# A change to a kernel

A Trainium2 kernel in raw Bass. Each change is traced through the code before it is run; then its result is given, and at the end why.

## The inputs

From the reference program:

~~~python
D_MODEL = 1024
BATCH = 1
SEQ = 512
DEPTH = 1
N_MEM = 256
SC_WIDTH = D_MODEL
SC_KERNEL = 3
CF_WIDTH = D_MODEL
CF_KERNEL = 31
XA_HEADS = 4
XA_HEAD_DIM = D_MODEL // XA_HEADS
PEER_HEADS = 8
PEER_NKEYS = 128
PEER_TOPK = 16
PEER_QDIM = 256
PEER_HALF = PEER_QDIM // 2
PEER_EXPERTS = PEER_NKEYS * PEER_NKEYS
PEER_CHUNK = 128
IN_COLS = 3 * SC_WIDTH + 2 * CF_WIDTH + 2 * D_MODEL
EPS = 1e-6
N_META = 16
D_FF = 2816
RET_HEADS = 4
RET_DK = 256
RET_DV = 512
RET_CHUNK = 128
ATT_HEADS = 8
ATT_DH = 128
IDX_HEADS = 8
IDX_DH = 64
TOPK_MAX = 256
DSA_QBLOCK = 32
ROPE_THETA = 10000.0
RET_QK = RET_HEADS * RET_DK
RET_V = RET_HEADS * RET_DV
ATT_W = ATT_HEADS * ATT_DH
IDX_Q = IDX_HEADS * IDX_DH
IN_SPLITS = (RET_QK, RET_QK, RET_V, RET_V, ATT_W, ATT_W, ATT_W, IDX_Q, IDX_DH, IDX_HEADS, D_MODEL, D_MODEL)
D_IN = sum(IN_SPLITS)
_drawn_inputs = setup_inputs
def setup_inputs(seed=0):
    out = dict(first_inputs(seed))
    for name, value in second_inputs(seed + 1).items():
        if name != "x":
            out[name + "_2"] = value
    return out
def setup_inputs(seed=0):
    import zlib
    import numpy as np
    out = dict(_drawn_inputs(seed))
    spreads = {}
    factors = {'cf_b_pw1': 3.134,
     'cf_ln_g': 2.995,
     'cf_ln_b': 3.303,
     'norm_xa_g': 5.986,
     'norm_mem_g': 5.062,
     'ffn1_norm_2': 5.226,
     'mix_norm_2': 3.769,
     'ffn2_norm_2': 7.048,
     'final_norm_2': 2.876}
    for name, (base, spread) in spreads.items():
        noise = np.random.default_rng([zlib.crc32(name.encode()), seed]).standard_normal(out[name].shape)
        drawn = base * np.exp(spread * noise) if base else spread * noise
        out[name] = __import__('jax').numpy.asarray(drawn.astype(out[name].dtype))
    for name, factor in factors.items():
        out[name] = (out[name] * factor).astype(out[name].dtype)
    return out
~~~

## The kernel

This version passes the check below. Parts that the changes do not touch are left out, as marked.

~~~python
from contextlib import ExitStack, contextmanager
from dataclasses import dataclass
import numpy as np
import concourse.bass as bass
from concourse import mybir
F32 = mybir.dt.float32
F32R = mybir.dt.float32r
BF16 = mybir.dt.bfloat16
U32 = mybir.dt.uint32
ACT = mybir.ActivationFunctionType
ALU = mybir.AluOpType
AX = mybir.AxisListType.X
P = 128
D = 1024
KT = D // P
S = 512
QT = S // P
META = 16
# ... lines 19 to 23 left out
XA_HEADS, XA_DT = 4, 2
XA_SCALE = 256 ** -0.5
PEER_HEADS, TOPK = 8, 16
# ... lines 27 to 29 left out
FT = FF // P
RET_HEADS, RET_DK, RET_DV = 4, 256, 512
# ... lines 32 to 37 left out
READY = 4
LOW = 6
SPLIT_BY_DVE = 6 * KT + READY + 3
# ... lines 41 to 58 left out
class Counter:
# ... lines 60 to 68 left out
    def value(self, shift=0):
        now = self.base + self.k + shift
        return now if self.i is None else self.i * self.per + now
# ... lines 72 to 75 left out
    def take(self):
        now = self.base + self.k
        self.k += 1
        slot, before = now % self.n, now // self.n
        if self.i is not None:
            assert self.per % self.n == 0
            before = self.i * (self.per // self.n) + before
        return self.first + slot, before
# ... lines 84 to 86 left out
class Chain(Counter):
    def __init__(self, eng, sem):
        super().__init__()
        self.eng, self.sem = eng, sem
    def step(self, ins):
        ins.then_inc(self.sem, 1)
        self.k += 1
    def wait(self, back=0):
        self.eng.wait_ge(self.sem, self.value(-back))
# ... lines 96 to 104 left out
HALF = S // 2
# ... lines 106 to 126 left out
FIRST = 128
QUERIES, OUTS = 6 * KT + 4 * KT + 8, 6 * KT + 4 * KT + 24
AGAIN = [*range(QUERIES, QUERIES + 8), *range(OUTS, FIRST)]
BLOCK1 = FIRST + len(AGAIN)
BLOCK2 = 4 * FT + 2 * 3 * KT + 5 + 12 * RET_HEADS + 6 * KT + 3 * ATT_HEADS
# ... lines 132 to 137 stand in the diff
def woven_by(t):
    if t < 0:
        return 0
# ... lines 141 to 173 left out
def choices_by(n):
    last = STEPS[-1] + STEP_LAG
    if n <= last:
        return (n + 1) * CHOICES // (last + 1)
# ... lines 178 to 183 stand in the diff
    whole = [(P, 0, T // P)]
    return whole + [(T % P, T // P, T // P + 1)] if T % P else whole
class Banks:
    def __init__(self, uses, *banks):
        self.uses, self.banks, self.n = uses, banks, 0
    def take(self):
        b = self.banks[self.n % len(self.banks)]
        self.n += 1
        self.uses[b] += 1
        return b, self.uses[b] - 1
# ... lines 194 to 203 left out
    for c, _ in counters:
# ... lines 205 to 207 left out
def build(nc, slabs_d, xT_d, memT_d, metaT_d, vecs_d, consts_d, consts16_d, subk_d, wi_d, peer_uv_d, out_d,
          n_slabs):
    ctx = ExitStack()
    with ctx:
        def sb(name, shape, dt=F32):
            return ctx.enter_context(nc.sbuf_tensor(name, shape, dt))
        def sem(name):
            return ctx.enter_context(nc.semaphore(name))
        slab_h = sb("slabs_rounded", [P, READY, D], F32R)
        low_at = nc.sbuf_base
        raw = sb("raw_slabs", [P, LOW, D])
        slab_l = nc.alloc_sbuf_tensor_at("slabs_remainder", [P, LOW, D], F32R, offset=low_at).ap()
        xT = sb("xT", [P, KT, T2])
# ... lines 221 to 247 left out
        SQ = ARENA - KT * T2
        sq = Part(SQ)(KT, T2)
# ... lines 250 to 265 left out
        B2 = 2 * PEER_HEADS
# ... lines 267 to 298 left out
        N = KT * HALF
        xop_both = tuple(pairs[:, :, j * N:(j + 1) * N].rearrange("p h (k n) -> p k h n", k=KT) for j in range(2))
        xop = [tuple(pairs[:, g, j * N:(j + 1) * N].rearrange("p (k n) -> p k n", k=KT) for j in range(2))
# ... lines 302 to 326 left out
        subs = [part(B2, P), sub_1, late_subs[:, 0], late_subs[:, 1]]
# ... lines 328 to 417 left out
        psum = ctx.enter_context(nc.psum_tensor("psum", [P, 8, 512], F32))
        slab_landed = [sem(f"slab_landed_{s}") for s in range(LOW)]
        slab_rounded = sem("slab_rounded")
        slab_ready = [sem(f"slab_ready_{s}") for s in range(READY)]
        rounded = sem("activation_rounded")
        split = sem("activation_split")
        slab_used = sem("slab_used")
        bank_full = [sem(f"bank_full_{b}") for b in range(8)]
        bank_free = [sem(f"bank_free_{b}") for b in range(8)]
# ... lines 427 to 450 left out
        norm_out = sem("norm_done")
        cf_centred = sem("conformer_centred")
        cf_silu = sem("conformer_silu")
        merged_done = sem("merged_done")
# ... lines 455 to 460 stand in the diff
        uv_landed = [sem(f"uv_landed_{j}") for j in range(SLOTS)]
        dotted = sem("dots_done")
        uv_used = [sem(f"uv_used_{j}") for j in range(SLOTS)]
# ... lines 464 to 485 left out
        def X(k):
            return xT[:, k, META:T2]
        FULL = ((0, S),)
# ... lines 489 to 495 left out
        def _(sp):
            for n in range(SLABS):
                if n == 0:
                    sp.wait_ge(x_loaded[KT // 2 - 1], 16)
                if n >= LOW:
                    sp.wait_ge(slab_used, n - LOW + 2)
                sp.dma_start(raw[:, n % LOW, :], slabs_d[SOURCE[n]])\
                    .then_inc(slab_landed[n % LOW], 16)
            sp.wait_ge(norm_out, KT * NORMS)
# ... lines 505 to 508 left out
        def _(pe):
# ... lines 510 to 519 left out
            class Slab:
                def __init__(self):
                    self.low = (slabs.base + slabs.k) % LOW
                    assert slabs.i is None or slabs.per % LOW == 0
                    self.slot, n = slabs.take()
                    pe.wait_ge(slab_ready[self.slot], n + 1)
                    self.told = False
                def add(self, out, tile, x, start, stop, values=False, width=P):
                    mine = slice(tile * width, (tile + 1) * width)
                    wh, wl = slab_h[:, self.slot, mine], slab_l[:, self.low, mine]
                    xh, xl = x
                    for j, (w, y) in enumerate(((wh, xh), (wh, xl), (wl, xh))):
                        a, b = (y, w) if values else (w, y)
                        m = pe.matmul(out, a, b, start=start and j == 0, stop=stop and j == 2)
                        if not self.told:
# ... lines 535 to 540 stand in the diff
                splits[0] += n
                pe.wait_ge(split, splits[0])
            def coming(n=KT):
                splits[0] += n
                return splits[0] - n
            def product(rhs, parts=FULL, off=0, since=None):
                w = Slab()
                for a, n in parts:
                    b = claim(gm)
                    for k in range(KT):
                        if since is not None and a == 0:
                            pe.wait_ge(split, since + k + 1)
                        m = w.add(psum[:, b, 0:n], k, cols(rhs, k, off + a, off + a + n), k == 0, k == KT - 1)
                    m.then_inc(bank_full[b], 1)
            def grab(ring):
                b, n = ring.take()
                pe.wait_ge(bank_free[b], n + 1)
                return b, n
            def emptied(bn):
                pe.wait_ge(bank_free[bn[0]], bn[1] + 2)
            def half_product(x, since=None, per=1):
                bn = grab(gm)
                w = Slab()
                for k in range(KT):
# ... lines 565 to 570 stand in the diff
                sums[0] += 1
                pe.wait_ge(tiles_summed, sums[0])
                for a, n in parts:
                    b = claim(at)
                    pe.matmul(psum[:, b, 0:n], ones[:, :], norm_rs[:, a:a + n], start=True, stop=True)\
                        .then_inc(bank_full[b], 1)
            def mean_squares(T):
                sums[0] += 1
                pe.wait_ge(tiles_summed, sums[0])
                b = claim(at)
                for j, (c, n) in enumerate(columns(T)):
                    m = pe.matmul(psum[0:n, b, j:j + 1], norm_rs[:, c:c + n], ones[:, 0:1], start=True, stop=True)
                m.then_inc(bank_full[b], 1)
            def spread(T):
                spreads[0] += 1
                pe.wait_ge(norm_recip, spreads[0])
                b = claim(at)
                for j, (c, n) in enumerate(columns(T)):
                    m = pe.matmul(psum[:, b, c:c + n], turned_recip[0:n, j:j + 1].to_broadcast([n, P]),
                                  ident[0:n, 0:n], start=True, stop=True)
                m.then_inc(bank_full[b], 1)
            def norm(T=S):
                mean_squares(T)
                spread(T)
                return coming()
            for b in range(8):
                pe.sem_inc(bank_free[b], 1)
            pe.wait_ge(loaded, 16 * 2)
            since = norm()
            with repeat(pe, 2, [(slabs, 24), (gm, 24)]):
                for c in range(4):
                    for j in range(6):
                        product(op, since=None if c or j else since)
# ... lines 604 to 609 left out
            mean_squares(S)
            since = coming()
            for i in range(4):
                for c in range(2):
                    product(op)
                    if i == c == 0:
                        spread(S)
                for c in range(2):
                    product(cfs, since=None if i or c else since)
            since = coming()
            for m in range(KT):
                product(op, since=None if m else since)
                if m == 1:
                    mean_squares(MEM)
                if m == 2:
                    spread(MEM)
            of_memory = coming()
            key_banks, query_banks, value_banks, turned_banks, sub_banks = {}, {}, {}, {}, {}
# ... lines 628 to 634 stand in the diff
                    w = Slab()
                    for j in range(KT // 2):
                        k = s * KT // 2 + j
                        for t, (b, _) in enumerate(banks):
                            m = w.add(psum[:, b, 0:256], j, cols(memN, k, t * P, (t + 1) * P), k == 0, k == KT - 1,
                                      True, 256)
                            if k == KT - 1:
                                m.then_inc(bank_full[b], 1)
            def head_scores(g, n):
                for d in range(XA_DT):
                    emptied(key_banks[n, d])
                    emptied(query_banks[n, d])
                b = claim(at)
                for j in range(2):
                    for d in range(XA_DT):
                        m = pe.matmul(psum[:, b, j * MEM:(j + 1) * MEM],
                                      xq[g][:, n, d * HALF + j * P:d * HALF + (j + 1) * P],
                                      xk[:, n, d * MEM:(d + 1) * MEM], start=d == 0, stop=d == XA_DT - 1)
                m.then_inc(bank_full[b], 1)
            def head_turned(g, n):
                pe.wait_ge(xa_probs, XA_HEADS * g + n + 1)
                b, _ = turned_banks[n] = grab(at)
# ... lines 657 to 660 left out
                m.then_inc(bank_full[b], 1)
            def head_sums(g, n):
# ... lines 663 to 666 left out
                for e in range(XA_DT):
# ... lines 668 to 670 left out
                m.then_inc(bank_full[b], 1)
            def subscores(g, j):
                emptied(sub_banks[j])
                b = claim(at)
                for t in range(2):
                    m = pe.matmul(psum[:, b, t * P:(t + 1) * P], pq[g][:, j % 4, t * P:(t + 1) * P],
# ... lines 677 to 683 stand in the diff
                for q in range(2):
                    b = claim(at)
                    for k in range(4):
                        m = pe.transpose(psum[:, b, k * P:(k + 1) * P], normed[:, 4 * q + k, t * P:(t + 1) * P],
                                         ident[:, :])
                    m.then_inc(bank_full[b], 1)
            head_key(0, 0)
            mean_squares(S)
            head_key(0, 1)
            spread(S)
            of_stream = coming()
            for n in range(1, XA_HEADS):
                for d in range(XA_DT):
                    head_key(n, d)
            for n in range(XA_HEADS):
                for d in range(XA_DT):
# ... lines 700 to 715 left out
            since = coming(XA_HEADS)
            out = Slab()
            b = claim(gm)
            for k in range(KT):
                if k == 6:
                    head_sums(0, 3)
                if k % 2 == 0:
                    pe.wait_ge(split, since + k // 2 + 1)
                m = out.add(psum[:, b, 0:HALF], k, cols(xop[0], k, 0, HALF), k == 0, k == KT - 1)
# ... lines 725 to 731 stand in the diff
            subscores(0, B2 - 1)
            assert slabs.value() == FIRST
            stream_rows(sq, 0)
            stream_rows(sq, 1)
            for n in range(XA_HEADS):
                for d in range(XA_DT):
                    head_query(1, n, d)
            def second_half():
# ... lines 740 to 762 left out
                since = coming(XA_HEADS)
# ... lines 764 to 773 left out
                since = coming()
# ... lines 775 to 790 left out
            def weigh(n):
# ... lines 792 to 796 left out
                for q in range(2):
# ... lines 798 to 802 left out
                    if p == PICKS - 1:
                        m.then_inc(bank_full[b], 1)
                if p < PICKS - 1:
                    m.then_inc(uv_used[slot], 1)
            def turn_rows(sums, turned):
                for q in range(2):
# ... lines 809 to 814 left out
                    m.then_inc(bank_full[b], 1)
# ... lines 816 to 839 left out
            def one(x, off, n, bank, col=0, since=None, per=1, tell=True):
                w = slab()
                for k in range(KT):
                    if since is not None and k % per == 0:
                        pe.wait_ge(split, since + k // per + 1)
                    m = w.add(psum[:, bank, col:col + n], k, cols(x, k, off, off + n), k == 0, k == KT - 1)
                if tell:
                    m.then_inc(bank_full[bank], 1)
# ... lines 848 to 853 left out
            def rows_of(x, off, meta, before=None):
                banks = [grab(gm), grab(gm)]
                m_bank = grab(at) if meta else None
                for s in range(KT // 2):
# ... lines 858 to 860 left out
                    for j in range(2):
                        k = 2 * s + j
                        how = (k == 0, k == KT - 1, True, S)
                        if meta:
                            m = w.add(psum[:, m_bank[0], :], j, cols(x, k, 0, P), *how)
                            if k == KT - 1:
                                m.then_inc(bank_full[m_bank[0]], 1)
                        for tt, (b, _) in enumerate(banks):
                            m = w.add(psum[:, b, :], j, cols(x, k, off + tt * P, off + (tt + 1) * P), *how)
                            if k == KT - 1:
                                m.then_inc(bank_full[b], 1)
                return banks + ([m_bank] if meta else [])
            def swiglu(x, hid, T):
                since = norm(T)
# ... lines 875 to 877 left out
                since = coming(FT)
                for c in range(KT):
                    b = claim(gm)
                    for s, nk in enumerate((8, 8, 6)):
                        w = slab()
                        for k in range(nk):
                            f = 8 * s + k
                            if c == 0:
                                pe.wait_ge(split, since + f + 1)
                            m = w.add(psum[:, b, 0:T], k, cols(hid, f, 0, T), f == 0, f == FT - 1)
                    m.then_inc(bank_full[b], 1)
            def mixer(h, r):
                x, nq = r.op, len(h.judged) * P
                since = norm(h.T)
# ... lines 892 to 900 left out
                m.then_inc(bank_full[b], 1)
                def index_scores():
# ... lines 903 to 905 left out
                    for j, tt in enumerate(h.judged):
                        w = (h.first + tt + 1) * P
                        g = 2 if 2 * w <= 512 else 1
                        for head in range(0, IDX_HEADS, g):
# ... lines 910 to 916 left out
                            m.then_inc(bank_full[b], 1)
                            yield
                def head_sums(i):
# ... lines 920 to 923 left out
                    m.then_inc(bank_full[b], 1)
# ... lines 925 to 931 left out
                for i in range(RET_HEADS):
# ... lines 933 to 951 left out
                    for s in range(-1, len(keys)):
# ... lines 953 to 961 left out
                        if c or s == len(keys) - 1:
                            m.then_inc(bank_full[b], 1)
# ... lines 964 to 967 left out
                    for e in range(4):
# ... lines 969 to 976 left out
                        if e % 2:
                            m.then_inc(bank_full[b], 1)
# ... lines 979 to 982 left out
                since = coming(2 * RET_HEADS)
                for c in range(KT):
# ... lines 985 to 987 left out
                    for s in range(2):
                        w = slab()
                        for k in range(KT):
                            if c == 0 and k % 2 == 0:
                                pe.wait_ge(split, since + 4 * s + k // 2 + 1)
                            m = w.add(psum[:, b, col:col + HALF], k, cols(r.yr_s, 8 * s + k, 0, HALF), s + k == 0,
                                      s == 1 and k == KT - 1)
                    if c % 2:
                        m.then_inc(bank_full[b], 1)
# ... lines 997 to 1003 left out
                def head_scores(i):
                    pe.wait_ge(att_rope, 2 * (ATT_HEADS * h.n + i + 1))
                    own = r.ak[:, i % 2]
                    for pieces in score_pieces(h):
# ... lines 1008 to 1016 left out
                        m.then_inc(bank_full[b], 1)
# ... lines 1018 to 1020 left out
                for i in range(ATT_HEADS):
# ... lines 1022 to 1027 left out
                    for pieces in turned_pieces(h):
# ... lines 1029 to 1032 left out
                        m.then_inc(bank_full[turned[-1][0]], 1)
# ... lines 1034 to 1037 left out
                    m.then_inc(bank_full[turned[-1][0]], 1)
# ... lines 1039 to 1051 left out
                    m.then_inc(bank_full[b], 1)
                    if i + 2 == ATT_HEADS:
                        one(x, h.off, HALF, claim(gm))
                for y in (r.opn, r.opm):
                    since = coming(KT // 2)
                    for c in range(KT // 2):
                        two(y, 0, HALF, None if c else since, 2)
            for h, r in zip(HALVES, rooms):
# ... lines 1060 to 1066 left out
                mean_squares(HALF)
                spread(HALF)
            totals.append((slabs.value(), *uses))
        @block.scalar
        def _(act):
# ... lines 1072 to 1078 left out
            def full(bn):
                act.wait_ge(bank_full[bn[0]], bn[1] + 1)
                return bn[0]
# ... lines 1082 to 1085 left out
            def round_(dst, src):
                act.activation(dst, src, ACT.Copy).then_inc(rounded, 1)
            ahead = Ahead()
            def split_ahead(n=1):
                for _ in range(n):
                    if ahead.i is None and ahead.base + ahead.k >= SLABS:
                        return
                    j, r = ahead.slot()
# ... lines 1094 to 1100 stand in the diff
                T = parts[-1][0] + parts[-1][1]
                for k in range(KT):
                    split_ahead(first[k] if first else 0)
                    if here and k % 2 == 0:
                        act.wait_ge(here[k // 2], 16)
                    for b, n in made[k] if made else ():
                        act.wait_ge(bank_free[b], n + 2)
                    if after_norm:
                        act.wait_ge(norm_out, KT * (norms[0] - 1) + k + 1)
                    act.activation(squares[:, k, 0:T], src[:, k, off:off + T], ACT.Square).then_inc(norm_sq, 1)
                    split_ahead(then[k] if then else 0)
                split_ahead(last)
                at.take(), at.take()
                turned_roots(T)
                if dst:
                    for k in range(KT):
                        if k in between:
                            between[k]()
                        act.wait_ge(norm_out, KT * (norms[0] - 1) + k + 1)
                        round_(tile_of(dst[0], k, T), as_tile_of(dst[0], sq[:, k, 0:T]))
                    splits[0] += KT
                    act.wait_ge(split, splits[0])
            for k in range(0, KT, 2):
                act.dma_start(xT[:, k:k + 2, META:T2], xT_d[:, k:k + 2, :]).then_inc(x_loaded[k // 2], 16)
            act.dma_start(vecs[:, :], vecs_d).then_inc(loaded, 16)
            act.dma_start(fixed[:, :], consts_d[:, 0:FIXED]).then_inc(loaded, 16)
            act.dma_start(xT[:, :, 0:META], metaT_d).then_inc(mem_loaded, 16)
            norm(xT, off=META, last=1, here=x_loaded, between={0: lambda: split_ahead(READY - 1)})
            with repeat(act, 2, [(gm, 24), (ahead, 24)]) as i:
                for c in range(4):
# ... lines 1131 to 1136 left out
                    act.activation(xs[:, c % 2, :], psum[:, b, :], ACT.Copy).then_inc(bank_free[b], 1)
# ... lines 1138 to 1151 left out
            for k in range(KT):
                if k in (0, 4):
                    split_ahead()
                act.wait_ge(norm_out, KT * (norms[0] - 1) + k + 1)
# ... lines 1156 to 1176 left out
            made = [[gm.take()] for _ in range(KT)]
# ... lines 1178 to 1180 left out
            def head_key(n, d):
                b = full(gm.take())
                act.activation(xk[:, n, d * MEM:(d + 1) * MEM], psum[:, b, 0:MEM], ACT.Copy).then_inc(bank_free[b], 1)
# ... lines 1184 to 1192 left out
            def head_exps(g, n, bn):
                b = bn[0]
                act.wait_ge(xa_bias, XA_HEADS * g + n + 1)
# ... lines 1196 to 1199 left out
                act.wait_ge(xa_exp, 2 * (XA_HEADS * g + n + 1))
                act.sem_inc(bank_free[b], 1)
            def head_turned(g, n):
                b = full(at.take())
                act.activation(xpt[g][:, n % 2, :], psum[:, b, :], ACT.Copy).then_inc(bank_free[b], 1)
            def head_sums(g, n):
                b = full(at.take())
                round_(xop[g][0][:, 2 * n:2 * n + 2, :], psum[:, b, :].rearrange("p (e n) -> p e n", e=2))
# ... lines 1208 to 1210 left out
            norm(xT, off=META, dst=xop_both, made=made, then=(0,) * 4 + (1, 1, 1, 0),
# ... lines 1212 to 1214 left out
            for n in range(XA_HEADS):
                for d in range(XA_DT):
# ... lines 1217 to 1230 left out
            head_sums(0, 2)
            head_turned(0, 3)
            head_sums(0, 3)
# ... lines 1234 to 1240 stand in the diff
            def stream_rows(rows):
                for row_of in rows:
                    for q in range(2):
# ... lines 1244 to 1254 stand in the diff
                for d in range(XA_DT):
                    head_query(1, n, d)
            def second_half():
# ... lines 1258 to 1285 left out
                for k in range(KT + 1):
# ... lines 1287 to 1289 left out
                    if k:
                        act.wait_ge(bank_free[before[0]], before[1] + 2)
                        act.activation(squares_b[:, k - 1, :], xT[:, k - 1, META + HALF:T2], ACT.Square)                            .then_inc(norm_sq, 1)
# ... lines 1293 to 1302 left out
                for k in range(KT):
                    act.wait_ge(norm_out, KT * (norms[0] - 1) + k + 1)
# ... lines 1305 to 1343 left out
            def take_sums(tt, sums, turned):
                for q in range(2):
                    b = full(sums[q])
                    if q:
                        act.sem_inc(uv_used[(tt * PICKS + PICKS - 1) % SLOTS], 1)
                    if turned:
                        pb, pn = turned[q]
                        act.wait_ge(bank_full[pb], pn + 1)
# ... lines 1352 to 1390 left out
            def square(dst, k, x0, n):
                act.activation(dst[:, k, 0:n], xT[:, k, x0:x0 + n], ACT.Square).then_inc(norm_sq, 1)
# ... lines 1393 to 1395 left out
            def round_normed(dst, src, n):
                for k in range(KT):
                    act.wait_ge(norm_out, KT * (norms[0] - 1) + k + 1)
# ... lines 1399 to 1425 left out
            def load(dst, col, done):
                act.dma_start(dst, consts_d[:, col:col + dst.shape[1]]).then_inc(done, 16)
            def mixer(h, r):
# ... lines 1429 to 1455 left out
                for i in range(RET_HEADS):
# ... lines 1457 to 1480 left out
                    for tt in range(2):
                        b = full(banks[tt])
                        act.activation(r.rv[:, tt, :], psum[:, b, :], ACT.Copy).then_inc(bank_free[b], 1)
                    if h.off:
                        b = full(meta)
                        act.activation(r.rvm, psum[0:META, b, :], ACT.Copy).then_inc(bank_free[b], 1)
# ... lines 1487 to 1496 left out
                    for e in range(2):
# ... lines 1498 to 1500 left out
                        act.activation(r.ry[:, 2 * e:2 * e + 2, :], y, ACT.Copy).then_inc(bank_free[b], 1)
# ... lines 1502 to 1569 left out
                for i in range(ATT_HEADS):
# ... lines 1571 to 1584 left out
                    act.activation(r.aptm, psum[0:META, b, 0:HALF], ACT.Copy).then_inc(bank_free[b], 1)
# ... lines 1586 to 1589 left out
                    act.activation(r.oT[:, i, :], psum[:, b, 0:HALF], ACT.Copy).then_inc(bank_free[b], 1)
# ... lines 1591 to 1610 left out
            for h, r in zip(HALVES, rooms):
# ... lines 1612 to 1618 left out
                for k in range(KT):
                    act.wait_ge(norm_out, KT * (norms[0] - 1) + k + 1)
# ... lines 1621 to 1646 left out
                if h.n == 0:
                    act.wait_ge(norm_out, KT * norms[0])
# ... lines 1649 to 1652 left out
        def _(dve):
# ... lines 1654 to 1658 left out
            def sync_apart():
                sync()
                dve.sem_inc(dve_passed, 1)
            def full(bn):
                dve.wait_ge(bank_full[bn[0]], bn[1] + 1)
                return bn[0]
            def remainder(dst, src, high):
                splits.k += 1
                dve.wait_ge(rounded, splits.value())
                dve.tensor_tensor(dst, src, high.bitcast(F32), ALU.subtract).then_inc(split, 1)
# ... lines 1669 to 1680 left out
            def turned_mean(T):
# ... lines 1682 to 1686 left out
                dve.sem_inc(bank_free[b], 1)
                dve.sem_inc(norm_mean, 1)
            def turned_reciprocal(T):
# ... lines 1690 to 1694 left out
                dve.sem_inc(norm_recip, 1)
            def norm(src, dst, gain, parts=FULL, off=0, dst_off=0, pair=None, squares=sq,
                     between={}):
                T = parts[-1][0] + parts[-1][1]
                for k in range(squared[0], KT):
                    sum_square(k, T, squares)
                squared[0] = 0
                turned_mean(T)
                turned_reciprocal(T)
                by = full(at.take())
                def rest(k):
                    if pair:
                        remainder(tile_of(pair[1], k, T), as_tile_of(pair[1], dst[:, k, 0:T]), tile_of(pair[0], k, T))
                for k in range(KT):
                    if k in between:
                        between[k]()
                    dve.scalar_tensor_tensor(out=dst[:, k, dst_off:dst_off + T], in0=src[:, k, off:off + T],
                                             scalar=vec(gain, k), in1=psum[:, by, 0:T], op0=ALU.mult, op1=ALU.mult)\
                        .then_inc(norm_out, 1)
                    if k:
                        rest(k - 1)
                norms[0] += 1
                dve.wait_ge(norm_out, KT * norms[0])
                dve.sem_inc(bank_free[by], 1)
                rest(KT - 1)
            def add_to_stream(scale=1.0, parts=FULL, off=META, summing=True, squares=sq):
                T = parts[-1][0] + parts[-1][1]
                for k in range(KT):
                    for a, n in parts:
                        b = full(gm.take())
                        x = xT[:, k, off + a:off + a + n]
# ... lines 1726 to 1735 left out
            dve.sem_inc(merged_done, 1)
            step(dve.memset(cfp[:, :, 0:CF_K - 1], 0.0))
            step(dve.memset(scp[:, :, 0:SC_K - 1], 0.0))
            sync()
# ... lines 1740 to 1746 stand in the diff
                slab_remainder(q)
            def gated(k):
                b = full(gm.take())
                dve.tensor_tensor(merged[:, k, :], psum[:, b, :], merged[:, k, :], ALU.mult).then_inc(bank_free[b], 1)
            for c in range(KT):
# ... lines 1752 to 1769 left out
                dve.sem_inc(scy_made, 1)
# ... lines 1771 to 1860 left out
            def head_rest(n, g, bn):
                b = full(bn)
                two = slice(2 * n, 2 * n + 2)
                remainder(xop[g][1][:, two, :], psum[:, b, :].rearrange("p (e n) -> p e n", e=2), xop[g][0][:, two, :])
                dve.wait_ge(split, splits.value())
                dve.sem_inc(bank_free[b], 1)
            norm(xT, sq, "norm_xa", off=META, pair=xop_both)
            skip(gm, 2 * XA_HEADS * XA_DT)
# ... lines 1869 to 1883 left out
            skip(at, 1)
            head_values(3)
            head_rest(2, 0, at.take())
            skip(at, 1)
# ... lines 1888 to 1894 stand in the diff
                some, rows = slice(h0, h1), slice(2 * h0, 2 * h1)
                four = [P, h1 - h0, TOPK, TOPK]
                tk_in = subs[tt]
                for q in halves_here:
# ... lines 1899 to 1913 left out
                cand = subs[tt].rearrange("p (h a) n -> p h (a n)", h=PEER_HEADS)
# ... lines 1915 to 1940 left out
                if h1 == PEER_HEADS:
                    dve.sem_inc(gate_in, 1)
# ... lines 1943 to 1971 left out
            def make_gates(tt):
# ... lines 1973 to 1977 left out
                sync()
                step(dve.tensor_tensor(gates[:, tt, :].rearrange("p (h k) -> p h k", h=PEER_HEADS),
                                       pk.fin_e, pk.fin_r.unsqueeze(2).to_broadcast([P, PEER_HEADS, TOPK]), ALU.mult))
# ... lines 1981 to 1995 stand in the diff
            skip(gm, XA_HEADS * XA_DT)
            drained(at)
            make_gates(0)
            dve.sem_inc(picked, 1)
# ... lines 2000 to 2009 left out
            def add_rows(tt, turned):
                for q in range(2):
                    b = full(turned[q])
                    x = xT[:, 4 * q:4 * q + 4, META + tt * P:META + (tt + 1) * P]
                    dve.tensor_tensor(x, psum[:, b, :].rearrange("p (k n) -> p k n", k=4), x, ALU.add)\
                        .then_inc(bank_free[b], 1)
            def choose_all():
                for tt in range(1, QT):
                    yield from choose(tt, 0, PEER_HEADS)
            def second_half():
                def point(s):
                    slab_remainder(FIRST + 8 + s + 2)
                head_max(0, 1)
                yield
# ... lines 2024 to 2031 stand in the diff
                head_max(2, 1)
                yield
                first = at.take()
# ... lines 2035 to 2052 left out
                for k in range(KT):
# ... lines 2054 to 2056 left out
                    x = xT[:, k, META + HALF:T2]
# ... lines 2058 to 2071 left out
                def normed(a, b):
                    for k in range(a, b):
                        dve.scalar_tensor_tensor(out=normed_b[:, k, :], in0=xT[:, k, META + HALF:T2],
                                                 scalar=vec("norm_peer", k), in1=psum[:, by, 0:HALF], op0=ALU.mult,
                                                 op1=ALU.mult).then_inc(norm_out, 1)
# ... lines 2077 to 2083 left out
                dve.wait_ge(norm_out, KT * norms[0])
                dve.sem_inc(bank_free[by], 1)
# ... lines 2086 to 2090 left out
                def sub_scores(j):
                    b = full(at.take())
                    dve.tensor_copy(late_subs[:, :, j, :], psum[:, b, 0:2 * P].rearrange("p (t n) -> p t n", t=2))\
                        .then_inc(bank_free[b], 1)
# ... lines 2095 to 2110 left out
            choosing, made = choose_all(), 0
            turned = None
            for n in range(PURE):
# ... lines 2114 to 2119 left out
                while made < choices_by(n):
                    next(choosing)
                    made += 1
                    if made % CHOICES == 0:
                        sync()
                        dve.sem_inc(picked, 1)
# ... lines 2126 to 2149 left out
            def add_sums(tt, sums):
                before = last_row[0]
                dve.wait_ge(uv_used[before % SLOTS], before // SLOTS + 1)
                for q in range(2):
                    b = full(sums[q])
                    if q:
                        dve.sem_inc(uv_used[(tt * PICKS + PICKS - 1) % SLOTS], 1)
# ... lines 2157 to 2214 left out
            def mixer(h, r):
# ... lines 2216 to 2218 left out
                def rope_blocks(dst, src, n, off, times):
# ... lines 2220 to 2230 left out
                    dve.sem_inc(idx_rope, 1)
                dve.wait_ge(index_loaded, 48 * (h.n + 1))
                nq = len(judged) * P
                for d in range(2):
# ... lines 2235 to 2239 left out
                    dve.sem_inc(bank_free[b], 1)
# ... lines 2241 to 2245 left out
                dve.sem_inc(bank_free[b], 1)
# ... lines 2247 to 2276 left out
                def index_done():
# ... lines 2278 to 2288 left out
                    dve.sem_inc(index_scored, 1)
# ... lines 2290 to 2296 left out
                def rope_pair(dst, banks, n, off):
# ... lines 2298 to 2307 left out
                    for b in banks:
                        dve.sem_inc(bank_free[b], 1)
# ... lines 2310 to 2312 left out
                    dve.sem_inc(ret_rope, 1)
                def finish_head(i):
# ... lines 2315 to 2320 left out
                    dve.sem_inc(ret_ms, 1)
# ... lines 2322 to 2433 left out
                def rope_halves(dst, b, t, n, off):
# ... lines 2435 to 2439 left out
                    dve.sem_inc(bank_free[b], 1)
                    step(dve.tensor_tensor(dst, dst, t, ALU.add))
                    sync()
                    dve.sem_inc(att_rope, 1)
# ... lines 2444 to 2504 left out
                for c in range(4):
# ... lines 2506 to 2513 left out
                    dve.sem_inc(bank_free[b], 1)
# ... lines 2515 to 2519 left out
                for c in range(4):
# ... lines 2521 to 2523 left out
                    x = xT[:, 2 * c:2 * c + 2, h.x0 + h.off:h.x0 + h.T]
# ... lines 2525 to 2530 left out
            for h, r in zip(HALVES, rooms):
                if h.n:
                    gm, at = Banks(uses, 0, 1, 2, 3), Banks(uses, 4, 5, 6, 7)
                norm(xT, xT, "final1", ((0, HALF),), h.x0 + h.off, dst_off=h.x0 + h.off, squares=r.squares)
                swiglu("ffn1", h.x0, h.T, r, r.op, r.squares)
                norm(xT, r.late, "mix2", ((0, h.T),), h.x0, pair=r.op, squares=r.squares_op)
                mixer(h, r)
                swiglu("ffn2", h.x0 + h.off, HALF, r, r.opn, r.squares_op)
                norm(xT, r.late, "final2", ((0, HALF),), h.x0 + h.off, squares=r.squares_op)
            totals.append((SLABS, *uses))
        @block.gpsimd
        def _(pool):
            def remainders(a, b):
                for n in range(a, b):
                    one_remainder(n)
            def one_remainder(n):
                j, r = n % READY, n % LOW
                pool.wait_ge(slab_rounded, n + 1)
# ... lines 2549 to 2555 stand in the diff
                if p == 0:
                    pool.wait_ge(picked, tt + 1)
                if turn:
                    pool.wait_ge(uv_used[slot], turn)
                pool.sem_inc(pool_passed, 1)
# ... lines 2561 to 2659 left out
    at = TABLES
# ... lines 2661 to 2685 left out
        "xT": tiles(ins["x"][0]),
# ... lines 2687 to 2701 left out
~~~

## The check

Each version is built for the chip and then run in the instruction-level simulator with its race detector on. The run must end, and the outputs must be finite and agree with the reference within bounds. A version can fail by a data race, a semaphore race, a deadlock, NaN or inf, wrong values, a read of memory that it has not written, or a refusal by the build. The simulator fills memory that was never written with NaN and refuses most reads of bytes that still belong to an earlier tile.

## Change 1, to the kernel above

~~~diff
--- before.py
+++ after.py
@@ -132,6 +132,8 @@
 SLABS = BLOCK1 + 2 * BLOCK2
 SOURCE = [*range(FIRST), *AGAIN, *range(FIRST, FIRST + BLOCK2), *range(FIRST, FIRST + BLOCK2)]
 assert len(SOURCE) == SLABS
+WHOLE = range(FIRST - 2 * PEER_HEADS, FIRST + XA_HEADS * XA_DT)
+NORMS_BEFORE_PEER = 4
 UP_AND_DOWN = 2 * FT + 3 * KT
 PURE = 2 * PICKS
 WOVEN = 2 * PICKS
@@ -178,6 +180,8 @@
     return min(3 * CHOICES, CHOICES + (n - last) * 2 * CHOICES // (PURE - 12 - last))
 GATE_PICK = {next(n for n in range(PURE) if choices_by(n) >= (tt - 1) * CHOICES + GATE_STEP): tt
              for tt in range(1, QT)}
+def rounded_with(q):
+    return q + 1 - (len(WHOLE) if q >= WHOLE.stop else 0)
 def columns(T):
     return [(c, min(P, T - c)) for c in range(0, T, P)]
 def turned_columns(T):
@@ -455,6 +459,7 @@
         xa_bias = sem("xa_negative_max")
         xa_exp = sem("xa_exp")
         xa_probs = sem("xa_probs")
+        sub_copied = sem("peer_sub_scores_copied")
         gate_in = sem("peer_gate_shifted")
         gate_exp = sem("peer_gate_exp")
         picked = sem("peer_picked")
@@ -535,6 +540,12 @@
                             m.then_inc(slab_used, 1)
                             self.told = True
                     return m
+                def add_whole(self, out, tile, x, start, stop):
+                    m = pe.matmul(out, raw[:, self.low, tile * P:(tile + 1) * P], x, start=start, stop=stop)
+                    if not self.told:
+                        m.then_inc(slab_used, 1)
+                        self.told = True
+                    return m
             def cols(x, k, a, b):
                 return tuple(t[:, k, a:b] for t in x)
             def await_split(n=KT):
@@ -565,6 +576,15 @@
                     if since is not None and k % per == 0:
                         pe.wait_ge(split, since + k // per + 1)
                     m = w.add(psum[:, bn[0], 0:HALF], k, cols(x, k, 0, HALF), k == 0, k == KT - 1)
+                m.then_inc(bank_full[bn[0]], 1)
+                return bn
+            def whole_product(off, since=None):
+                bn = grab(gm)
+                w = Slab()
+                for k in range(KT):
+                    if since is not None:
+                        pe.wait_ge(norm_out, since + k + 1)
+                    m = w.add_whole(psum[:, bn[0], 0:HALF], k, sq[:, k, off:off + HALF], k == 0, k == KT - 1)
                 m.then_inc(bank_full[bn[0]], 1)
                 return bn
             def column_sums(parts=FULL):
@@ -628,7 +648,10 @@
             def head_key(n, d):
                 key_banks[n, d] = half_product(memN, None if n or d else of_memory)
             def head_query(g, n, d):
-                query_banks[n, d] = half_product(xop[g], None if g or n or d else of_stream)
+                if g:
+                    query_banks[n, d] = whole_product(HALF)
+                else:
+                    query_banks[n, d] = half_product(xop[g], None if n or d else of_stream)
             def head_values(n):
                 banks = value_banks[n] = [grab(gm) for _ in range(MT)]
                 for s in range(2):
@@ -677,7 +700,10 @@
                                   subk[:, j % 2, :], start=True, stop=True)
                 m.then_inc(bank_full[b], 1)
             def peer_query(g, j, since):
-                sub_banks[j] = half_product(xop[g], None if j else since)
+                if g:
+                    sub_banks[j] = half_product(xop[g], None if j else since)
+                else:
+                    sub_banks[j] = whole_product(0, None if j else since)
                 if j:
                     subscores(g, j - 1)
             def stream_rows(normed, t):
@@ -725,7 +751,9 @@
             m.then_inc(bank_full[b], 1)
             for _ in range(KT - 1):
                 half_product(xop[0])
-            since = norm(HALF)
+            mean_squares(HALF)
+            spread(HALF)
+            since = KT * NORMS_BEFORE_PEER
             pe.wait_ge(subk_loaded, 16)
             for j in range(B2):
                 peer_query(0, j, since)
@@ -1094,7 +1122,10 @@
                     act.wait_ge(slab_landed[r], ahead.landed())
                     if ahead.reused():
                         act.wait_ge(slab_used, ahead.value(2 - READY))
-                    act.activation(slab_h[:, j, :], raw[:, r, :], ACT.Copy).then_inc(slab_rounded, 1)
+                    if ahead.i is None and ahead.value() in WHOLE:
+                        act.sem_inc(slab_ready[j], 1)
+                    else:
+                        act.activation(slab_h[:, j, :], raw[:, r, :], ACT.Copy).then_inc(slab_rounded, 1)
                     ahead.k += 1
             def norm(src, parts=FULL, off=0, dst=op, made=None, after_norm=False, squares=sq, first=(), then=(),
                      between={}, last=0, here=None):
@@ -1234,7 +1265,7 @@
             splits[0] += XA_HEADS
             split_ahead()
             act.dma_start(subk, subk_d).then_inc(subk_loaded, 16)
-            norm(xT, ((0, HALF),), off=META, dst=xop[0], made=[[gm.take()] for _ in range(KT)], then=(1,) * 7 + (0,))
+            norm(xT, ((0, HALF),), off=META, dst=None, made=[[gm.take()] for _ in range(KT)], then=(1,) * 7 + (0,))
             def peer_query(g, j):
                 b = full(gm.take())
                 act.activation(pq[g][:, j % 4, :], psum[:, b, 0:HALF], ACT.Copy).then_inc(bank_free[b], 1)
@@ -1244,11 +1275,19 @@
                         b = full(at.take())
                         act.activation(row_of[:, q * 512:(q + 1) * 512], psum[:, b, :], ACT.Copy)\
                             .then_inc(bank_free[b], 1)
+            def sub_scores(j):
+                b = full(at.take())
+                for t in range(2):
+                    act.activation(subs[t][:, j, :], psum[:, b, t * P:(t + 1) * P], ACT.Copy).then_inc(sub_copied, 1)
+                act.wait_ge(sub_copied, 2 * j + 2)
+                act.sem_inc(bank_free[b], 1)
             for j in range(B2):
                 peer_query(0, j)
-                at.take()
+                if j:
+                    sub_scores(j - 1)
                 if ahead.value() < FIRST + READY - 1:
                     split_ahead()
+            sub_scores(B2 - 1)
             assert ahead.value() == FIRST + READY - 1, ahead.value()
             stream_rows(hrow[0:2])
             for n in range(XA_HEADS):
@@ -1740,7 +1779,7 @@
             norm(xT, sq, "norm_mix", off=META, pair=op, between={0: lambda: dve.wait_ge(loaded, 16 * 2)})
             def slab_remainder(q):
                 j, r = q % READY, q % LOW
-                dve.wait_ge(slab_rounded, q + 1)
+                dve.wait_ge(slab_rounded, rounded_with(q))
                 dve.tensor_tensor(slab_l[:, r, :], raw[:, r, :], slab_h[:, j, :].bitcast(F32), ALU.subtract)\
                     .then_inc(slab_ready[j], 1)
             for q in range(READY, 2 * READY):
@@ -1888,7 +1927,7 @@
             head_rest(3, 0, at.take())
             add_to_stream(parts=((0, HALF),))
             drained(gm)
-            norm(xT, sq, "norm_peer", ((0, HALF),), off=META, pair=xop[0])
+            norm(xT, sq, "norm_peer", ((0, HALF),), off=META)
             def choose(tt, h0, h1):
                 pk = picking[min(tt, 1)]
                 halves_here, heads = range(2 * h0, 2 * h1), range(h0, h1)
@@ -1981,15 +2020,9 @@
                 sync()
                 dve.sem_inc(gates_made, 1)
             for j in range(B2):
-                gm.take()
-                bn = at.take()
-                b = full(bn)
-                step(dve.tensor_copy(subs[0][:, j, :], psum[:, b, 0:P]))
-                step(dve.tensor_copy(subs[1][:, j, :], psum[:, b, P:2 * P]))
-                sync()
-                dve.sem_inc(bank_free[b], 1)
+                gm.take(), at.take()
                 if j % 2:
-                    dve.wait_ge(bank_free[b], bn[1] + 2)
+                    dve.wait_ge(sub_copied, 2 * j + 2)
                     for _ in choose(0, j // 2, j // 2 + 1):
                         pass
             skip(at, 4)
@@ -2024,8 +2057,10 @@
                 head_max(1, 1)
                 yield
                 head_probs(0, 1)
+                slab_remainder(FIRST + 8)
                 yield
                 head_probs(1, 1)
+                slab_remainder(FIRST + 9)
                 skip(at, 1)
                 yield
                 skip(at, 1)
@@ -2549,7 +2584,7 @@
                 pool.tensor_tensor(slab_l[:, r, :], raw[:, r, :], slab_h[:, j, :].bitcast(F32), ALU.subtract)\
                     .then_inc(slab_ready[j], 1)
             remainders(0, READY)
-            remainders(SPLIT_BY_DVE, FIRST + 8 + 2)
+            remainders(SPLIT_BY_DVE, WHOLE[0])
             for n in range(QT * PICKS):
                 tt, p = divmod(n, PICKS)
                 slot, turn = n % SLOTS, n // SLOTS
~~~

### Trace

1. Hunks in order.
 - `WHOLE = range(112, 136)`, `NORMS_BEFORE_PEER = 4`.
 - `rounded_with(q)`: q+1, less 24 from q = 136.
 - New semaphore `sub_copied`.
 - PE `add_whole` (fp32 matmul from `raw`) and `whole_product` (moving operand `sq`).
 - `head_query(1, ..)` and `peer_query(0, ..)` use `whole_product`.
 - PE `norm(HALF)` loses its `coming()`.
 - ACT `split_ahead` replaces rounding by `sem_inc(slab_ready[j])` for `WHOLE`; the ACT norm takes `dst=None`; ACT `sub_scores` takes over the copies to `subs[0]` and `subs[1]`.
 - DVE `slab_remainder` waits on `rounded_with(q)`; norm_peer loses `pair`; the copy loop goes; remainders 136 and 137 are added.
 - Pool's second range stops at 112, formerly 138.

2. Is every slab made ready exactly once? `SPLIT_BY_DVE` = 48+4+3 = 55. Pool covers 55..111, ACT 112..135, DVE 136 and 137, and `point(s)` starts at `FIRST + 8 + s + 2` = 138. There is no gap or overlap across this boundary. `slab_l` lies on `raw`'s bytes, so a remainder for 112..135 would destroy the raw operand; no printed line makes one.

3. Rounding counts. ACT rounds 0..111, giving `slab_rounded` = 112; slab 136 makes it 113. `rounded_with(136)` = 137-24 = 113, and 137 gives 114. Below 112 the count is q+1. DVE is exact. Pool's `pool.wait_ge(slab_rounded, n + 1)` is unadjusted: right for n up to 111, but for any n from 136 it would ask for 24 more than ACT has rounded. Does Pool call `one_remainder` later? The printed calls stop at 111; lines 2561 to 2659 are left out. This remains open.

4. Does `slab_ready[j]` gain a semaphore race through an additional incrementer? For slab 112, j = 0, ACT first waits `slab_used` ≥ 112+2-4 = 110. The increment sits on a slab's first matmul, so 110 means slab 109 has begun and slab 108, the slot's former user, is finished. PE had met its wait for 108 before that. Slab 136 is ordered after 132 through `slab_used` ≥ 134 before ACT rounds it, and DVE follows the rounding. The increments are chained.

5. Can PE read `raw` before the load, or SP overwrite it early? ACT passes `wait_ge(slab_landed[r], ahead.landed())` before its `sem_inc`; both are sequencer work in order, with no ACT data write to outrun. SP reloads slot r for slab n at `slab_used` ≥ n-4, meaning slab n-5 has begun and n-6 is finished. `add_whole` keeps the increment on its first matmul (`self.told`), k = 0, while `bank_full` goes on k = 7. The Trainium skill's TensorE page states that matmuls start and complete in program order, so the inference holds.

6. Operands. `raw` is F32 by `sb`'s default, 128x128 per tile; `sq` is already an operand of fp32 transposes with `ident`. Output is 256 fp32 columns, within one bank. No separate weight load is coded. The pairing is legal.

7. First values of `sq`. Printed norms before norm_peer: mix, conformer (`mean_squares(S)` with a later `spread(S)`), memory, xa: four, 32 increments. PE waits 32+k+1, the last being 40. DVE's `scalar_tensor_tensor` increments `norm_out` per k, so `sq[:, k, 0:256]` is written. For g = 1, `sq[:, k, 256:512]` is read: norm_xa wrote it over 512 columns, while norm_peer and its squares touch `0:T` with T = 256. The second half still holds norm_xa, as XA queries need, ordered by the wait of 40.

8. Does anything overwrite `sq[:, :, 256:512]` before the g = 1 queries? Its last reader moves from before norm_peer to slab 135, beyond `stream_rows`. `sq` is an arena part; the layout and later writers (gather slots) are mostly left out. DVE's `drained(at)` before `picked` orders row turns, not these gm products. No printed overlay conflicts, so this is a residual risk.

9. Split and rounded counts. PE drops one `coming()` of 8; ACT with `dst=None` drops 8 `round_` and `splits[0] += KT`; DVE without `pair` drops 8 `remainder`. Three counters fall alike. ACT also loses waits on `norm_out` and `split`; its next read is `full(gm.take())`, whose product follows PE's wait of 40.

10. `sub_scores` by hand. j = 0: `peer_query(0, 0)`, no take. j = 1: query 1, then score bank 0, two copies, wait 2, free. j = 8: score 7, wait 16. After the loop score 15, wait 32. Sixteen at-takes, as before, in the same order before `stream_rows`. PE emits product j, then subscores j-1, matching. DVE also takes sixteen.

11. DVE reading `subs`. At j = 1 it waits 4, both rows of head 0 copied; at j = 15, 32. Only ACT increments, two per j, and waits for both before `sem_inc(bank_free[b], 1)`. `choose(0, h, h+1)` works in rows 2h..2h+1, so ACT's later rows are disjoint. `subs[1]` is complete at 32, before `choose_all`.

12. Could ACT's write to `subs` outrun an earlier user of the bytes? The chain is DVE norm_peer → `norm_out` 40 → PE product → ACT. Before the change DVE wrote these bytes directly after that norm, so what ordered earlier users before DVE now orders them before ACT. The removed `sync()` covered the copies, which `sub_copied` now covers.

13. Deadlock in the loop? The assert ends `ahead` at 131, so it starts at 115 or later. At j, PE needs slab 112+j, announced by then. `split_ahead` of 115+j waits `slab_used` ≥ 113+j, met by the first matmul of product j, which ACT has already consumed. `sub_scores(j-1)` needs product j, query copy j-1 and, for PE's `claim(at)`, a score bank freed after its earlier use. No cycle.

14. DVE's new remainders: 136 waits for ACT's rounding of 136, needing slab 132 finished. `head_probs(0, 1)` follows g = 1 scores, hence at least query slabs 128 and 129. The remaining queries need nothing from the DVE steps printed there. ACT's exact rounding position is in omitted lines, but DVE takes 138 soon afterwards, so 136 is rounded earlier on the same in-order path. PE first needs 136 at the output projection, later than the second head's probabilities. It closes on the printed order.

15. Weighing. Counts, slots, banks and first writes agree. The riskiest new access is the matmul from `raw[:, self.low, ..]`, closed by `act.wait_ge(slab_landed[r], ahead.landed())` before `sem_inc`. Two matters stay unseen: a later Pool remainder with the unadjusted count (a hang), and reuse of `sq`'s second half (a race). Neither is shown by a printed line. The forecast is a pass.

Verdict before the run: it passes the check (chance of passing: 70 in 100).

### Result

The version passed the check. It also gave the right result on a Trainium2 chip.

## Why change 1 passed

A near version failed with a data race:

~~~text
RaceCondition: Single-core race (core 0)
WRITE(buffer_3_float32_52) without proper synchronization with prior op READ(buffer_3_float32_52) which is PE instruction #2778, but this WRITE is only synchronized with PE instructions through #2769.
Prior Instruction I-4156 :  PE Matmult wait:S[slab_ready_1]>=29 out=[dt.float32@psum_set+512:[[4096, 128], [1, 256]]] in=[dt.float32@buffer_3_float32_52_set:[[4224, 128], [1, 256]], dt.float32@raw_slabs_set+5120:[[6144, 128], [1, 128]]] start_tensor_calc=True stop_tensor_calc=False tile_size=(128, 128) tile_position=(0, 0)  update:S[slab_used]++1
[cut]
~~~

From that version to this one:

~~~diff
--- before.py
+++ after.py
@@ -134,5 +134,5 @@
 assert len(SOURCE) == SLABS
 WHOLE = range(FIRST - 2 * PEER_HEADS, FIRST + XA_HEADS * XA_DT)
-NORMS_BEFORE_PEER = 3
+NORMS_BEFORE_PEER = 4
 UP_AND_DOWN = 2 * FT + 3 * KT
 PURE = 2 * PICKS
~~~

The easiest place to break was PE reading `sq` as fp32 with neither rounding nor remainder in between. Only `pe.wait_ge(norm_out, since + k + 1)` in `whole_product` now orders the first peer product behind DVE's normalisation. `norm_out` rises by 8 per norm. Four norms come earlier, so it already stands at 32; `since = KT * NORMS_BEFORE_PEER` = 32 makes PE wait for 33 to 40, norm_peer's own increments.

In the near version `since` is 24. The waits 25 to 32 are met by the previous norm, and PE may read `sq` before DVE rewrites it. The message fits: `slab_ready_1` at 29 is slab 113 (slot 1, turn 28), which lies in `raw` at 5 × 1024 = 5120, and the 256 columns at offset 0 are k = 0 of product 1. The unnamed writer is likely norm_peer's `scalar_tensor_tensor` into `sq`, synchronized through PE #2769, likely the end of `spread(HALF)`.

Product 1 has no `norm_out` wait of its own. Here PE's program order behind product 0's waits protects it. The rule comes from the code: a wait on a cumulative semaphore must exceed every increment made before the intended one. The near version was not run on a chip.

The trace in hindsight. The forecast was right. Step 7 decided it: four earlier norms, 32 increments, last wait 40, which is exactly the count the near version gets wrong. Steps 8, 12 and 14 rested partly on left-out lines: the arena layout, earlier users of `subs`, and the second half's order on ACT and PE. Step 3 left a later Pool remainder open. The pass settles for the simulator that no such Pool wait hangs and that no race on the second half of `sq` is reported; the chip run gave the right result as well.

To carry over. When a wait on a per-use completion count is replaced by a wait on a cumulative semaphore with a hand-written base, count every earlier increment of it and check that the first wait exceeds their total.
